# A change to a kernel

A Trainium2 kernel in Tile. Each change is traced through the code before it is run; then its result is given, and at the end why.

## The inputs

From the reference program:

~~~python
D_MODEL = 1024
BATCH = 1
SEQ = 1024
DEPTH = 1
GRID_W = 64
CTX_LEN = 256
N_MIXERS = 2
N_HY_LAYERS = (DEPTH + N_MIXERS - 1) // N_MIXERS
N_ML_LAYERS = DEPTH // N_MIXERS
EPS = 1e-6
SHORT_W = 3
HY_EMB_BANDS = 16
HY_EMB_DIM = 1 + 2 * HY_EMB_BANDS
HY_FILTER_WIDTH = 64
HY_MAX_DECAY = math.log(1e-2) / 0.3
HY_MIN_DECAY = math.log(1e-2) / 1.5
ML_INNER = 2 * D_MODEL
ML_HEADS = 4
ML_HEAD_DIM = ML_INNER // ML_HEADS
ML_QKV_BLOCK = 4
ML_N_BLOCKS = ML_INNER // ML_QKV_BLOCK
ML_CHUNK = 128
ML_NORM_EPS = 1e-5
FFN_HIDDEN = 2816
kernel_name = 'hyena_mlstm_prefix_dit'
~~~

The reference program's inputs, by name, type and shape:

~~~text
x: float32 [1, 1024, 1024]
c: float32 [1, 1024]
ctx: float32 [1, 256, 1024]
c_ctx: float32 [1024]
mod_w: float32 [1, 1024, 6144]
mod_b: float32 [1, 6144]
norm_g: float32 [1, 2, 1024]
final_g: float32 [1024]
hy_w_in: float32 [1, 1024, 3072]
hy_b_in: float32 [1, 3072]
hy_sc_w: float32 [1, 3, 3072]
hy_sc_b: float32 [1, 3072]
hy_f_w1: float32 [1, 33, 64]
hy_f_b1: float32 [1, 64]
hy_f_w2: float32 [1, 64, 64]
hy_f_b2: float32 [1, 64]
hy_f_w3: float32 [1, 64, 64]
hy_f_b3: float32 [1, 64]
hy_f_wout: float32 [1, 64, 2048]
hy_freq: float32 [1, 64]
hy_bias: float32 [1, 1024]
hy_w_out: float32 [1, 1024, 1024]
hy_b_out: float32 [1, 1024]
ml_w_in: float32 [0, 1024, 4096]
ml_conv_w: float32 [0, 3, 2048]
ml_conv_b: float32 [0, 2048]
ml_wq: float32 [0, 512, 4, 4]
ml_wk: float32 [0, 512, 4, 4]
ml_wv: float32 [0, 512, 4, 4]
ml_w_gate: float32 [0, 6144, 16]
ml_b_gate: float32 [0, 16]
ml_norm_w: float32 [0, 2048]
ml_skip: float32 [0, 2048]
ml_w_down: float32 [0, 2048, 1024]
ffn_w_up: float32 [1, 1024, 5632]
ffn_conv_w: float32 [1, 3, 3, 2816]
ffn_conv_b: float32 [1, 2816]
ffn_w_down: float32 [1, 2816, 1024]
~~~

## The kernel

This version passes the check below. Parts that the changes do not touch are left out, as marked.

~~~python
import math
from contextlib import ExitStack
import numpy as np
import concourse.bass as bass
import concourse.tile as tile
from concourse import mybir
from concourse._compat import with_exitstack
F32 = mybir.dt.float32
F32R = mybir.dt.float32r
AF = mybir.ActivationFunctionType
ALU = mybir.AluOpType
PSUM = bass.MemoryType.PSUM
DRAM = bass.MemoryType.DRAM
L = 1024
D = 1024
NF = 2048
FH = 2816
NHT = FH // 128
KT = D // 128
EPS = 1e-6
MAGIC = 12582912.0
C1 = 6.28125
C2 = float(np.float32(2 * math.pi - C1))
PI_LO = 3.1415925
class Kern:
    def __init__(self, ctx, tc, a):
        self.ctx, self.tc, self.nc, self.a = ctx, tc, tc.nc, a
    def pool(self, name, **kw):
        return self.ctx.enter_context(self.tc.tile_pool(name=name, **kw))
    def mm3(self, out, lh, ll, rh, rl, start, stop):
        mm = self.nc.tensor.matmul
        mm(out=out, lhsT=lh, rhs=rh, start=start, stop=False)
        mm(out=out, lhsT=lh, rhs=rl, start=False, stop=False)
        mm(out=out, lhsT=ll, rhs=rh, start=False, stop=stop)
    def split(self, hi, lo, src):
        self.nc.scalar.activation(out=hi, in_=src, func=AF.Copy)
        self.nc.vector.tensor_tensor(out=lo, in0=src, in1=hi.bitcast(F32), op=ALU.subtract)
    def bank(self, tag, name):
        return self.ps.tile([128, 512], F32, tag=tag, name=name, bufs=4)
    def run(self):
# ... lines 41 to 48 left out
        with ExitStack() as s1:
            self.fp = s1.enter_context(tc.tile_pool(name="fp", bufs=2))
            s2 = s1.enter_context(ExitStack())
            self.sp = s2.enter_context(tc.tile_pool(name="sp", bufs=1))
            self.filter_loads()
# ... lines 54 to 57 left out
            self.hT = {}
            for ct in (8, 16):
                self.prefetch(self.a["hy_w_in"][ct], f"in{ct}")
            self.filter_late()
            self.first_norm(0)
            self.first_norm(1)
            self.pads = [self.xtile(i, [128, L + 2], f"pad{i}") for i in range(2)]
            for p in self.pads:
                nc.vector.memset(p[:, 0:1], 0.0)
                nc.vector.memset(p[:, L + 1:L + 2], 0.0)
            self.main = self.main_gen()
            self.weave(self.plan1())
            s2.close()
            self.np_ = s1.enter_context(tc.tile_pool(name="np", bufs=1))
            self.weave(self.plan2())
            self.qsplit()
        self.fp = None
        self.op = self.pool("op", bufs=1)
        self.outproj()
        self.ffn_up()
        self.ffn_down()
    def xtile(self, i, shape, name):
        return self.xp.tile(shape, F32, tag=f"x{i}", name=name)
    def weave(self, plan):
        for gens, nmain in plan:
            steps = sum(n for n, _ in gens)
            g = self.chain(gens)
            done = 0
            for m in range(nmain):
                next(self.main)
                want = steps * (m + 1) // nmain
                while done < want:
                    next(g)
                    done += 1
            for _ in g:
                pass
    def chain(self, gens):
        for n, g in gens:
            for _ in range(n):
                if next(g, None) is None:
                    break
                yield 1
    def seq(self, *gs):
        for g in gs:
            yield from g
    def both(self, g, h):
        while True:
            a, b = next(g, None), next(h, None)
            if a is None and b is None:
                return
            yield 1
    def plan1(self):
        return [([(35, self.both(self.kern_gen(), self.slow(2, self.seq(self.mod_gen(2), self.mod_gen(4)))))], 8)]
    def slow(self, n, g):
        for _ in g:
            for _ in range(n):
                yield 1
    def plan2(self):
        return [
            ([(34, self.both(self.kspec_gen(), self.slow(4, self.mod_gen(3)))), (11, self.zfft_a(0))], 4),
            ([(20, self.zfft_b(0))], 4),
            ([(11, self.zfft_a(1)), (20, self.zfft_b(1))], 5),
            ([(11, self.gate_gen(0))], 2),
            ([(11, self.gate_gen(1))], 1),
        ]
    def consts(self):
        nc, a, cp = self.nc, self.a, self.cp
        self.ones = cp.tile([128, 128], F32, name="ones")
        nc.vector.memset(self.ones, 1.0)
        self.cvec = self.vec("c", [128, KT], nc.sync)
        self.scl = cp.tile([128, KT], F32, name="scl")
        nc.scalar.activation(out=self.scl, in_=self.cvec, func=AF.Silu)
        self.mshift = {ch: cp.tile([128, KT], F32, name=f"mod{ch}") for ch in (0, 1, 3, 4)}
        self.invn = cp.tile([128, KT], F32, name="invn")
        dr = self.dr
        self.dk = dr.tile([16, 128, D], F32, name="dk")
        self.kd = dr.tile([16, 128, D], F32, name="kd")
        self.dz = [dr.tile([16, 128, 512], F32, name=f"dz{h}") for h in range(2)]
        self.dd = [dr.tile([16, 128, 512], F32, name=f"dd{h}") for h in range(2)]
        self.du = dr.tile([NHT, 128, L], F32, name="du")
        self.dg = [dr.tile([128, D], F32, name=f"dg{i}") for i in range(2)]
    def vec(self, name, shape, eng):
        t = self.cp.tile(shape, F32, name="v_" + name)
        eng.dma_start(out=t, in_=self.a[name])
        return t
    def more_consts(self):
        nc, a, cp = self.nc, self.a, self.cp
        self.ident = self.vec("eye", [128, 128], nc.scalar)
        self.modb = self.vec("mod_b", [128, 6, KT], nc.scalar)
        self.ng = self.vec("norm_g", [128, 2, KT], nc.scalar)
        self.b_in = self.vec("hy_b_in", [128, 24], nc.gpsimd)
        self.sc_w = self.vec("hy_sc_w", [128, 24, 3], nc.gpsimd)
# ... lines 150 to 152 left out
        self.aih = cp.tile([128, 64], F32R, name="aih")
        self.ail = cp.tile([128, 64], F32R, name="ail")
        nc.gpsimd.dma_start(out=self.aih, in_=a["k_ai"][0])
        nc.gpsimd.dma_start(out=self.ail, in_=a["k_ai"][1])
    def htile(self, k, th, hl, name, dt=F32R):
        return self.hp.tile([128, 512], dt, tag=f"h{hl}{k}_{th}", name=name)
    def ftile(self, tag, name, dt=F32, bufs=3):
        return self.fp.tile([128, 512], dt, tag=tag, name=name, bufs=bufs)
    def filter_loads(self):
        nc, a, sp = self.nc, self.a, self.sp
        fw = self.fp.tile([128, 512], F32, tag="az", name="fw", bufs=1)
        nc.vector.memset(fw, 0.0)
        self.fw = [fw[0:66 if i == 0 else 128, 128 * i:128 * i + 128] for i in range(3)]
        self.pos = [self.ftile("kii", f"pos{h}", bufs=2) for h in range(2)]
        self.fv = sp.tile([128, 4], F32, name="fv")
# ... lines 168 to 175 left out
    def filter_late(self):
        nc, a, sp = self.nc, self.a, self.sp
        wo = self.wp.tile([128, D], F32, tag="raw", name="wo", bufs=3)
        nc.sync.dma_start(out=wo[0:64], in_=a["hy_f_wout"][:, 0:D])
        nc.sync.dma_start(out=wo[64:128], in_=a["hy_f_wout"][:, D:2 * D])
        self.woh = sp.tile([128, D], F32R, name="woh")
        self.wol = sp.tile([128, D], F32R, name="wol")
# ... lines 183 to 185 left out
        self.delta = sp.tile([128, D], F32, name="delta")
        nc.sync.dma_start(out=self.delta, in_=a["k_delta"].broadcast_to([128, D]))
        self.tneg = sp.tile([128, 16], F32, name="tneg")
        nc.sync.dma_start(out=self.tneg, in_=a["k_tneg"])
        self.akh = sp.tile([128, 128], F32R, name="akh")
        self.akl = sp.tile([128, 128], F32R, name="akl")
        nc.gpsimd.dma_start(out=self.akh, in_=a["k_a"][0])
        nc.gpsimd.dma_start(out=self.akl, in_=a["k_a"][1])
    def filter_mlp(self):
        nc, a, sp = self.nc, self.a, self.sp
        fv = self.fv
        self.s_h = sp.tile([128, 16, 128], F32R, name="s_h")
        self.s_l = sp.tile([128, 16, 128], F32R, name="s_l")
        zero = sp.tile([64, 1024], F32, tag="kacc", name="zero")
# ... lines 200 to 204 left out
        fb = self.cp.tile([128, 3], F32, name="fb")
        nc.vector.tensor_scalar(out=fb, in0=fv[:, 0:3], scalar1=fv[:, 3:4], scalar2=None, op0=ALU.mult)
        cur = [self.pos[hf][0:66] for hf in range(2)]
        for ly, w in enumerate(self.fw):
            for hf in range(2):
                p = self.bank("ax", f"mlp{hf}{ly}")
                nc.tensor.matmul(out=p, lhsT=w, rhs=cur[hf], start=True, stop=True)
                pre = self.ftile("r", f"pre{hf}{ly}")
                nc.scalar.activation(out=pre, in_=p, func=AF.Identity, scale=fv[:, 3:4], bias=fb[:, ly:ly + 1])
                n = self.ftile("o", f"n{hf}{ly}")
                nc.vector.tensor_scalar(out=n, in0=pre, scalar1=1.0 / (2 * math.pi), scalar2=MAGIC, op0=ALU.mult, op1=ALU.add)
                nc.vector.tensor_scalar(out=n, in0=n, scalar1=MAGIC, scalar2=None, op0=ALU.subtract)
                for c in (C1, C2):
                    nc.vector.scalar_tensor_tensor(out=pre, in0=n, scalar=-c, in1=pre, op0=ALU.mult, op1=ALU.add)
                nc.vector.tensor_scalar(out=pre, in0=pre, scalar1=PI_LO, scalar2=-PI_LO, op0=ALU.min, op1=ALU.max)
                h = self.ftile("t1", f"hs{hf}{ly}", bufs=2)
                nc.scalar.activation(out=h, in_=pre, func=AF.Sin)
                cur[hf] = h
        for hf in range(2):
            hv = cur[hf].rearrange("p (n i s) -> p n i s", n=8, i=16)
            for g in range(2):
# ... lines 226 to 228 left out
                dl = self.s_l[pr, :, o:o + 32].rearrange("p i (n s) -> p n i s", n=8)
                nc.scalar.activation(out=dh, in_=hv[pr], func=AF.Copy)
                nc.vector.tensor_tensor(out=dl, in0=hv[pr], in1=dh.bitcast(F32), op=ALU.subtract)
    def mod_gen(self, ch):
        nc, a = self.nc, self.a
        acc = [self.ftile("kii", f"macc{ch}{h}", bufs=2) for h in range(2)] if self.fp else [self.op.tile([128, 512], F32, tag="ot", name=f"macc{ch}{h}", bufs=2) for h in range(2)]
        for kt in range(KT):
            w = self.wp.tile([128, D], F32, tag="raw", name=f"mw{ch}_{kt}", bufs=3)
            nc.sync.dma_start(out=w, in_=a["mod_w"][kt * 128:kt * 128 + 128, ch * D:ch * D + D])
            for h in range(2):
                wv = w[:, h * 512:h * 512 + 512]
                if kt == 0:
                    nc.vector.tensor_scalar(out=acc[h], in0=wv, scalar1=self.scl[:, 0:1], scalar2=None, op0=ALU.mult)
                else:
                    nc.vector.scalar_tensor_tensor(out=acc[h], in0=wv, scalar=self.scl[:, kt:kt + 1], in1=acc[h], op0=ALU.mult, op1=ALU.add)
            if kt == KT - 1:
                if ch in (3, 4):
                    p = self.bank("ax", f"mv{ch}")
                    for j in range(KT):
                        nc.tensor.matmul(out=p[:, j:j + 1], lhsT=acc[j // 4][:, j % 4 * 128:j % 4 * 128 + 128], rhs=self.ones[:, 0:1], start=True, stop=True)
                    self.mod_fin(ch, p)
                else:
                    self.mod_row(ch, acc)
            yield 1
    def mod_fin(self, ch, p):
        nc = self.nc
        t = self.mshift[ch]
        nc.vector.tensor_tensor(out=t, in0=p[:, 0:KT], in1=self.modb[:, ch], op=ALU.add)
        if ch in (1, 4):
            nc.vector.scalar_tensor_tensor(out=t, in0=t, scalar=1.0, in1=self.ng[:, ch // 4], op0=ALU.add, op1=ALU.mult)
    def mod_row(self, ch, acc):
        nc = self.nc
        for h in range(2):
            b = self.ftile("r", f"mrow{ch}{h}") if self.fp else self.op.tile([128, 512], F32, tag="nt", name=f"mrow{ch}{h}", bufs=2)
            nc.sync.dma_start(out=b[0:1], in_=self.a["mod_b_row"][:, ch * D + h * 512:ch * D + h * 512 + 512])
            nc.vector.tensor_tensor(out=acc[h][0:1], in0=acc[h][0:1], in1=b[0:1], op=ALU.add)
            p = self.bank("ax", f"mr{ch}{h}")
            nc.tensor.matmul(out=p, lhsT=self.ones, rhs=acc[h], start=True, stop=True)
            if ch == 5:
                nc.scalar.activation(out=self.g2[:, h * 512:h * 512 + 512], in_=p, func=AF.Copy)
                continue
            o = self.ftile("o", f"mro{ch}{h}")
            nc.scalar.activation(out=o, in_=p, func=AF.Copy)
            nc.sync.dma_start(out=self.dg[0][:, h * 512:h * 512 + 512], in_=o)
    def mods_start(self):
        nc, a = self.nc, self.a
        ND = 2
        for ch in (1, 0):
            ps = [self.bank("mm", f"ms{ch}{h}") for h in range(2)]
            acc = [self.ftile("hl"[h], f"msa{ch}{h}") for h in range(2)]
            for kt in range(KT):
                for h in range(2):
                    wv = self.msw[ch, kt, h]
                    if kt == 0:
                        nc.vector.tensor_scalar(out=acc[h], in0=wv, scalar1=self.scl[:, 0:1], scalar2=None, op0=ALU.mult)
                    elif kt < ND:
                        nc.vector.scalar_tensor_tensor(out=acc[h], in0=wv, scalar=self.scl[:, kt:kt + 1], in1=acc[h], op0=ALU.mult, op1=ALU.add)
                    else:
                        nc.tensor.matmul(out=ps[h][0:1], lhsT=self.scl[:, kt:kt + 1], rhs=wv, start=kt == ND, stop=kt == KT - 1)
                    if kt == ND + 1:
                        nc.tensor.matmul(out=ps[h][0:1], lhsT=self.ones[:, 0:1], rhs=acc[h], start=False, stop=False)
            p = self.bank("ax", f"mv{ch}")
            for h in range(2):
                row = self.ftile("krr", f"mrow{ch}{h}", bufs=2)
                nc.vector.tensor_copy(out=row[0:1], in_=ps[h][0:1])
                for j in range(4):
                    nc.tensor.matmul(out=p[:, h * 4 + j:h * 4 + j + 1], lhsT=row[0:1, j * 128:j * 128 + 128], rhs=self.ones[0:1, 0:1], start=True, stop=True)
            self.mod_fin(ch, p)
    def rstd(self, ss, n, name):
        nc, cp = self.nc, self.cp
        v = cp.tile([128, n], F32, tag="rs_v", name=name + "v", bufs=2)
        nc.vector.tensor_scalar(out=v, in0=ss, scalar1=1.0 / D, scalar2=EPS, op0=ALU.mult, op1=ALU.add)
        r = cp.tile([128, n], F32, tag="rs_r", name=name + "r", bufs=2)
        nc.scalar.activation(out=r, in_=v, func=AF.Sqrt)
        nc.vector.reciprocal(out=r, in_=r)
        t = cp.tile([128, n], F32, tag="rs_t", name=name + "t", bufs=2)
        nc.vector.tensor_tensor(out=t, in0=r, in1=r, op=ALU.mult)
        nc.vector.tensor_tensor(out=t, in0=t, in1=v, op=ALU.mult)
        nc.vector.tensor_scalar(out=t, in0=t, scalar1=-0.5, scalar2=1.5, op0=ALU.mult, op1=ALU.add)
        nc.vector.tensor_tensor(out=r, in0=r, in1=t, op=ALU.mult)
        return r
    def norm_T(self, xs, g, sh, dst, junk, tmpf, name):
        nc, cp = self.nc, self.cp
        ss = cp.tile([128, 4], F32, tag="ss", name=name + "ss", bufs=2)
        for j, (x, _) in enumerate(xs):
            nc.scalar.activation(out=junk(), in_=x, func=AF.Square, accum_out=ss[:, j:j + 1])
        r = self.rstd(ss, 4, name)
        for j, (x, xn) in enumerate(xs):
            nc.vector.tensor_scalar(out=xn, in0=x, scalar1=r[:, j:j + 1], scalar2=None, op0=ALU.mult)
        for kt in range(KT):
            p = self.bank("ax", f"{name}p{kt}")
            for j, (_, xn) in enumerate(xs):
                nc.tensor.transpose(out=p[:, j * 128:j * 128 + 128], in_=xn[:, kt * 128:kt * 128 + 128], identity=self.ident)
            t = tmpf(f"{name}t{kt}")
            if kt % 2 == 0:
                nc.scalar.activation(out=t, in_=p, func=AF.Identity, scale=g[:, kt:kt + 1], bias=sh[:, kt:kt + 1])
            else:
                nc.vector.tensor_scalar(out=t, in0=p, scalar1=g[:, kt:kt + 1], scalar2=sh[:, kt:kt + 1], op0=ALU.mult, op1=ALU.add)
            h, l = dst(kt)
            self.split(h, l, t)
    def first_loads(self):
# ... lines 330 to 336 left out
        for ch in (1, 0):
            for kt in range(KT):
                for h in range(2):
                    w = self.htile(n // 4, n % 4 // 2, "hl"[n % 2], f"mw{ch}_{kt}{h}", F32)
# ... lines 341 to 344 left out
            if ch == 1:
                for t in range(4):
                    nc.sync.dma_start(out=self.xin[t], in_=a["x"][t * 128:t * 128 + 128])
    def first_norm(self, th):
        nc, a = self.nc, self.a
        xt = self.xin[th * 4:th * 4 + 4]
        def dst(kt):
            h = self.htile(kt, th, "h", f"hTh{kt}_{th}")
            l = self.htile(kt, th, "l", f"hTl{kt}_{th}")
            self.hT[kt, th] = (h, l)
            return h, l
        def junk():
            return self.sp.tile([128, D], F32, tag="kacc", name="junk")
        self.norm_T([(xt[j], xt[j]) for j in range(4)], self.mshift[1], self.mshift[0], dst, junk,
                    lambda n: self.ftile("r", n), f"n1{th}")
    def pipe(self, stages, items):
        items = list(items)
        state = {}
        for t in range(len(items) + len(stages) - 1):
            for j in range(len(stages) - 1, -1, -1):
                if 0 <= t - j < len(items):
                    it = items[t - j]
                    stages[j](it, state.setdefault(it, {}))
            yield 1
    def kern_gen(self):
        nc, a = self.nc, self.a
        acc = self.sp.tile([128, D], F32, tag="kacc", name="kacc")
        def s0(it, d):
            i, hf = it
            cs = slice(hf * 512, hf * 512 + 512)
            d["p"] = p = self.bank("ax", f"kp{i}{hf}")
            self.mm3(p, self.s_h[:, i], self.s_l[:, i], self.woh[:, cs], self.wol[:, cs], True, True)
            d["dec"] = dec = self.ftile("zs", f"dec{i}{hf}", bufs=2)
            nc.scalar.activation(out=dec, in_=self.delta[:, cs], func=AF.Exp, scale=self.tneg[:, i:i + 1])
        def s1(it, d):
            i, hf = it
            cs = slice(hf * 512, hf * 512 + 512)
            d["kn"] = kn = self.ftile("t1", f"kn{i}{hf}", bufs=2)
            nc.vector.tensor_tensor(out=kn, in0=d["p"], in1=d["dec"], op=ALU.mult)
            if i == 15:
                nc.scalar.activation(out=acc[:, cs], in_=kn, func=AF.Abs)
            else:
                ab = self.ftile("krr", f"ab{i}{hf}", bufs=2)
                nc.scalar.activation(out=ab, in_=kn, func=AF.Abs)
                nc.vector.tensor_tensor(out=acc[:, cs], in0=acc[:, cs], in1=ab, op=ALU.add)
            if i == 0:
                pn = self.bank("ax", f"pn{hf}")
                nc.tensor.matmul(out=pn[0:1, :], lhsT=self.ones[:, 0:1], rhs=acc[:, cs], start=True, stop=True)
                row = self.ftile("r", f"brow{hf}")
                nc.sync.dma_start(out=row[0:1], in_=a["hy_bias"][:, cs])
                nc.vector.tensor_tensor(out=row[0:1], in0=pn[0:1, :], in1=row[0:1], op=ALU.mult)
                nc.vector.tensor_tensor(out=kn[0:1, :], in0=kn[0:1, :], in1=row[0:1], op=ALU.add)
                pc = self.bank("ax", f"pc{hf}")
                for j in range(4):
                    nc.tensor.matmul(out=pc[:, j:j + 1], lhsT=acc[:, hf * 512 + j * 128:hf * 512 + j * 128 + 128], rhs=self.ones[:, 0:1], start=True, stop=True)
                nc.vector.reciprocal(out=self.invn[:, hf * 4:hf * 4 + 4], in_=pc[:, 0:4])
        def s2(it, d):
            i, hf = it
            h = self.ftile("h", f"kh{i}{hf}", F32R)
            l = self.ftile("l", f"kl{i}{hf}", F32R)
            self.split(h, l, d["kn"])
            d["p2"] = p2 = self.bank("ax", f"ka{i}{hf}")
            self.mm3(p2, self.akh, self.akl, h, l, True, True)
        def s3(it, d):
            i, hf = it
            o = self.ftile("o", f"ko{i}{hf}")
            nc.scalar.activation(out=o, in_=d["p2"], func=AF.Copy)
            nc.sync.dma_start(out=self.dk[:, i * 8:i * 8 + 8, hf * 512:hf * 512 + 512], in_=o)
        yield from self.pipe([s0, s1, s2, s3], [(i, hf) for i in range(15, -1, -1) for hf in range(2)])
    def bmat(self, name, k2):
        b = self.fp.tile([128, 256], F32R, tag="bm", name=f"{name}{k2}", bufs=4)
        self.nc.gpsimd.dma_start(out=b, in_=self.a[name][k2])
        return b[:, 0:128], b[:, 128:256]
    def kspec_gen(self):
        nc = self.nc
        bm = {}
        def s0(it, d):
            k2, hf = it
            if hf == 0:
                bm[k2] = self.bmat("k_b", k2)
            d["r"] = r = self.ftile("r", f"kr{k2}{hf}")
            nc.sync.dma_start(out=r, in_=self.dk[k2, :, hf * 512:hf * 512 + 512])
        def s1(it, d):
            k2, hf = it
            h = self.ftile("h", f"krh{k2}{hf}", F32R)
            l = self.ftile("l", f"krl{k2}{hf}", F32R)
            self.split(h, l, d["r"])
            d["p"] = p = self.bank("ax", f"ks{k2}{hf}")
            self.mm3(p, *bm[k2], h, l, True, True)
        def s2(it, d):
            k2, hf = it
            o = self.ftile("o", f"kso{k2}{hf}")
            nc.scalar.activation(out=o, in_=d["p"], func=AF.Copy)
            nc.sync.dma_start(out=self.kd[k2, :, hf * 512:hf * 512 + 512], in_=o)
        yield from self.pipe([s0, s1, s2], [(k2, hf) for k2 in range(16) for hf in range(2)])
    def wtile(self, src, name, shape3=None):
        nc = self.nc
        raw = self.wp.tile([128, D], F32, tag="raw", name="wr" + name, bufs=3)
        nc.sync.dma_start(out=raw if shape3 is None else raw.rearrange("p (a b) -> p a b", a=shape3), in_=src)
        h = self.wp.tile([128, D], F32R, tag="wh", name="wh" + name, bufs=2)
        l = self.wp.tile([128, D], F32R, tag="wl", name="wl" + name, bufs=2)
        return raw, h, l
    pre = {}
    def prefetch(self, src, name):
        if name not in self.pre:
            raw, wh, wl = self.wtile(src, name)
            self.split(wh, wl, raw)
            self.pre[name] = (wh, wl)
        return self.pre[name]
    def proj(self, src, name, tags=("mm", "mm")):
        wh, wl = self.prefetch(src, name)
        del self.pre[name]
        ps = [self.bank(tags[h], f"{name}p{h}") for h in range(2)]
        for h in range(2):
            for kt in range(KT):
                ks = slice(kt * 128, kt * 128 + 128)
                rh, rl = self.hT[kt, h]
                self.mm3(ps[h], wh[:, ks], wl[:, ks], rh, rl, kt == 0, kt == KT - 1)
        return ps
    def inproj(self, ct, out):
        nc = self.nc
        ps = self.proj(self.a["hy_w_in"][ct], f"in{ct}")
        pad = self.pads[self.npad % 2]
        self.npad += 1
        for h in range(2):
            nc.scalar.activation(out=pad[:, 1 + h * 512:513 + h * 512], in_=ps[h], func=AF.Identity, bias=self.b_in[:, ct:ct + 1])
        w = self.sc_w
        nc.scalar.activation(out=out, in_=pad[:, 1:L + 1], func=AF.Identity, scale=w[:, ct, 1:2], bias=self.sc_b[:, ct:ct + 1])
        nc.vector.scalar_tensor_tensor(out=out, in0=pad[:, 0:L], scalar=w[:, ct, 0:1], in1=out, op0=ALU.mult, op1=ALU.add)
        nc.vector.scalar_tensor_tensor(out=out, in0=pad[:, 2:L + 2], scalar=w[:, ct, 2:3], in1=out, op0=ALU.mult, op1=ALU.add)
    npad = 0
    def main_gen(self):
        nc = self.nc
        self.zq = {}
        self.x0 = {}
        for ct in range(8):
            x1 = self.xtile(2, [128, L], f"x1_{ct}")
            self.inproj(8 + ct, x1)
            yield 1
            v = self.xtile(3, [128, L], f"v_{ct}")
            self.inproj(16 + ct, v)
            if ct < 4:
                z = self.xtile(4 + ct, [128, 8, 16, 8], f"zq{ct}")
            else:
                z = self.np_.tile([128, 8, 16, 8], F32, tag=f"z{ct % 4}", name=f"zq{ct}")
            nc.vector.tensor_tensor(out=z.rearrange("p q n r -> p n q r"),
                                    in0=x1.rearrange("p (n q r) -> p n q r", n=16, q=8),
                                    in1=v.rearrange("p (n q r) -> p n q r", n=16, q=8), op=ALU.mult)
            self.zq[ct] = z
            yield 1
        for ct in range(8):
            if ct < 4:
                self.x0[ct] = self.np_.tile([128, L], F32, tag=f"g{ct}", name=f"x0_{ct}")
            else:
                self.x0[ct] = self.xtile(ct, [128, L], f"x0_{ct}")
            self.inproj(ct, self.x0[ct])
            yield 1
    def zfft_a(self, hf):
        nc, a = self.nc, self.a
        az = self.fp.tile([128, 512], F32R, tag="az", name=f"az{hf}", bufs=1)
        nc.gpsimd.dma_start(out=az, in_=a["k_az"])
        def s0(q, d):
            d["pt"] = pt = self.bank("ax", f"zt{hf}{q}")
            for j in range(4):
                nc.tensor.transpose(out=pt[:, j * 128:j * 128 + 128], in_=self.zq[hf * 4 + j][:, q].rearrange("p n r -> p (n r)"), identity=self.ident)
        def s1(q, d):
            d["h"] = self.ftile("h", f"zh{hf}{q}", F32R)
            d["l"] = self.ftile("l", f"zl{hf}{q}", F32R)
            self.split(d["h"], d["l"], d["pt"])
        def s2(q, d):
            for m in range(2):
                d[m] = p = self.bank("ax", f"za{hf}{q}{m}")
                self.mm3(p, az[:, m * 128:m * 128 + 128], az[:, 256 + m * 128:384 + m * 128], d["h"], d["l"], True, True)
        def s3(q, d):
            for m in range(2):
                o = self.ftile("o", f"zo{hf}{q}{m}")
                nc.scalar.activation(out=o, in_=d[m], func=AF.Copy)
                i = 2 * q + m
                nc.sync.dma_start(out=self.dz[hf][:, i * 8:i * 8 + 8], in_=o)
        yield from self.pipe([s0, s1, s2, s3], range(8))
    def zfft_b(self, hf):
        nc, a = self.nc, self.a
        cs = slice(hf * 512, hf * 512 + 512)
        def s0(k2, d):
            n = f"{hf}{k2}"
            d["b"] = self.bmat("k_b", k2)
            d["bi"] = self.bmat("k_bi", k2)
            d["r"] = r = self.ftile("r", "zr" + n)
            nc.sync.dma_start(out=r, in_=self.dz[hf][k2])
            d["krr"] = krr = self.ftile("krr", "krr" + n, bufs=2)
            d["kii"] = kii = self.ftile("kii", "kii" + n, bufs=2)
            for g in range(2):
                nc.sync.dma_start(out=krr[64 * g:64 * g + 64], in_=self.kd[k2, 0:64, cs])
                nc.sync.dma_start(out=kii[64 * g:64 * g + 64], in_=self.kd[k2, 64:128, cs])
            if k2 == 0:
                nc.sync.dma_start(out=krr[64:65], in_=self.kd[0, 64:65, cs])
                nc.vector.memset(kii[0:1], 0.0)
                nc.vector.memset(kii[64:65], 0.0)
        def s1(k2, d):
            n = f"{hf}{k2}"
            h = self.ftile("h", "zbh" + n, F32R)
            l = self.ftile("l", "zbl" + n, F32R)
            self.split(h, l, d["r"])
            d["p"] = p = self.bank("ax", "zs" + n)
            self.mm3(p, *d["b"], h, l, True, True)
        def s2(k2, d):
            n = f"{hf}{k2}"
            p = d["p"]
            zs = self.ftile("zs", "zsw" + n, bufs=2)
            nc.scalar.activation(out=zs[0:64], in_=p[64:128], func=AF.Copy, scale=-1.0)
            nc.scalar.activation(out=zs[64:128], in_=p[0:64], func=AF.Copy)
            d["t1"] = t1 = self.ftile("t1", "t1" + n, bufs=2)
            nc.vector.tensor_tensor(out=t1, in0=p, in1=d["krr"], op=ALU.mult)
            nc.vector.tensor_tensor(out=zs, in0=zs, in1=d["kii"], op=ALU.mult)
            nc.vector.tensor_tensor(out=t1, in0=t1, in1=zs, op=ALU.add)
        def s3(k2, d):
            n = f"{hf}{k2}"
            yh = self.ftile("h", "yh" + n, F32R)
            yl = self.ftile("l", "yl" + n, F32R)
            self.split(yh, yl, d["t1"])
            d["p2"] = p2 = self.bank("ax", "zd" + n)
            self.mm3(p2, *d["bi"], yh, yl, True, True)
        def s4(k2, d):
            o = self.ftile("o", f"zdo{hf}{k2}")
            nc.scalar.activation(out=o, in_=d["p2"], func=AF.Copy)
            nc.sync.dma_start(out=self.dd[hf].rearrange("i (k s) c -> i k s c", k=16)[:, k2], in_=o)
        yield from self.pipe([s0, s1, s2, s3, s4], range(16))
    def gate_gen(self, hf):
        nc = self.nc
        def s0(ip, d):
            for j in range(2):
                i = 2 * ip + j
                d["r", j] = r = self.ftile("r", f"gr{hf}{i}")
                nc.sync.dma_start(out=r, in_=self.dd[hf][i])
        def s1(ip, d):
            for j in range(2):
                i = 2 * ip + j
                h = self.ftile("h", f"gh{hf}{i}", F32R)
                l = self.ftile("l", f"gl{hf}{i}", F32R)
                self.split(h, l, d["r", j])
                d["p", j] = p = self.bank("ax", f"gp{hf}{i}")
                self.mm3(p[0:64], self.aih, self.ail, h, l, True, True)
        def s2(ip, d):
            d["y"] = y = self.ftile("t1", f"gy{hf}{ip}", bufs=2)
            for j in range(2):
                nc.scalar.activation(out=y[64 * j:64 * j + 64], in_=d["p", j][0:64], func=AF.Copy)
            d["pt"] = pt = self.bank("ax", f"gt{hf}{ip}")
            for c in range(4):
                nc.tensor.transpose(out=pt[:, c * 128:c * 128 + 128], in_=y[:, c * 128:c * 128 + 128], identity=self.ident)
        def s3(ip, d):
            pt = d["pt"]
            for c in range(4):
                xv = self.x0[hf * 4 + c].rearrange("p (n i r) -> p n i r", n=16, i=8)[:, :, ip]
                nc.vector.tensor_tensor(out=xv, in0=pt[:, c * 128:c * 128 + 128].rearrange("p (r n) -> p n r", n=16), in1=xv, op=ALU.mult)
        yield from self.pipe([s0, s1, s2, s3], range(8))
    def qsplit(self):
        self.q = q = {}
        for ct in range(KT):
            for th in range(2):
                h = self.htile(ct, th, "h", f"qh{ct}_{th}")
                l = self.htile(ct, th, "l", f"ql{ct}_{th}")
                self.split(h, l, self.x0[ct][:, th * 512:th * 512 + 512])
                q[ct, th] = (h, l)
    def outproj(self):
        nc, a, op, q = self.nc, self.a, self.op, self.q
        g1 = op.tile([128, D], F32, tag="bc0", name="g1")
        nc.sync.dma_start(out=g1, in_=self.dg[0])
        g1b = op.tile([128, D], F32, tag="bc1", name="g1b")
        nc.sync.dma_start(out=g1b, in_=a["hy_b_out"].broadcast_to([128, D]))
        nc.vector.tensor_tensor(out=g1b, in0=g1b, in1=g1, op=ALU.mult)
        self.x1 = [self.xtile(t, [128, D], f"x1o_{t}") for t in range(8)]
        h2T = {}
        for th in range(2):
            x1 = self.x1[th * 4:th * 4 + 4]
            for j in range(4):
                t = th * 4 + j
                nc.sync.dma_start(out=x1[j], in_=a["x"][t * 128:t * 128 + 128])
                nc.vector.tensor_tensor(out=x1[j], in0=x1[j], in1=g1b, op=ALU.add)
            for dh in range(2):
                ds = slice(dh * 512, dh * 512 + 512)
                ps = [self.bank("mm" if dh == 0 else "ax", f"op{th}{dh}{j}") for j in range(4)]
                for cp in range(4):
                    src = a["hy_w_out"].rearrange("(j a p) d -> j p a d", a=2, p=128)[cp][:, :, ds]
                    raw, wh, wl = self.wtile(src, f"o{th}{dh}{cp}", 2)
                    for b in range(2):
                        ct = 2 * cp + b
                        bs = slice(b * 512, b * 512 + 512)
                        sc = self.invn[:, ct:ct + 1]
                        nc.scalar.activation(out=wh[:, bs], in_=raw[:, bs], func=AF.Copy, scale=sc)
                        nc.vector.scalar_tensor_tensor(out=wl[:, bs], in0=raw[:, bs], scalar=sc, in1=wh[:, bs].bitcast(F32), op0=ALU.mult, op1=ALU.subtract)
                        qh, ql = q[ct, th]
                        for j in range(4):
                            js = slice(j * 128, j * 128 + 128)
                            self.mm3(ps[j], qh[:, js], ql[:, js], wh[:, bs], wl[:, bs], ct == 0, ct == KT - 1)
                for j in range(4):
                    t = op.tile([128, 512], F32, tag="ot", name=f"ot{th}{dh}{j}", bufs=2)
                    nc.vector.tensor_tensor(out=t, in0=ps[j], in1=g1[:, ds], op=ALU.mult)
                    nc.vector.tensor_tensor(out=x1[j][:, ds], in0=x1[j][:, ds], in1=t, op=ALU.add)
            def dst(kt):
                if th == 0:
                    h = op.tile([128, 512], F32R, tag=f"h2h{kt}", name=f"h2h{kt}_0")
                    l = op.tile([128, 512], F32R, tag=f"h2l{kt}", name=f"h2l{kt}_0")
                else:
                    h = self.htile(kt, 0, "h", f"h2h{kt}_1")
                    l = self.htile(kt, 0, "l", f"h2l{kt}_1")
                h2T[kt, th] = (h, l)
                return h, l
            xn = [op.tile([128, D], F32, tag=f"xn{j}", name=f"xn{th}{j}") for j in range(4)]
            self.norm_T([(x1[j], xn[j]) for j in range(4)], self.mshift[4], self.mshift[3], dst,
                        lambda: op.tile([128, D], F32, tag="junk", name="junk2"),
                        lambda n: op.tile([128, 512], F32, tag="nt", name=n, bufs=2), f"n2{th}")
        self.hT = h2T
    def ffn_up(self):
        nc, a, op = self.nc, self.a, self.op
        pads = [op.tile([128, 18, 66], F32, name=f"fpad{i}", tag=f"fpad{i}") for i in range(2)]
        for p in pads:
            nc.vector.memset(p, 0.0)
        self.g2 = op.tile([128, D], F32, tag="bc0", name="g2")
        mods = self.mod_gen(5)
        for t in range(NHT):
            next(mods, None)
            g = self.proj(a["ffn_w_up"][NHT + t], f"ug{t}")
            pad = pads[t % 2]
            acc = op.tile([128, L], F32, tag=f"xn{t % 2}", name=f"facc{t}")
            for h in range(2):
                nc.scalar.activation(out=pad[:, 1 + 8 * h:9 + 8 * h, 1:65], in_=g[h].rearrange("p (r c) -> p r c", r=8), func=AF.Copy)
            for h in range(2):
                nc.scalar.activation(out=acc[:, h * 512:h * 512 + 512], in_=g[h], func=AF.Identity, scale=self.cw[:, t, 4:5], bias=self.cb[:, t:t + 1])
            av = acc.rearrange("p (r c) -> p r c", r=16)
            for dy in range(3):
                for dx in range(3):
                    if dy == 1 and dx == 1:
                        continue
                    i = dy * 3 + dx
                    nc.vector.scalar_tensor_tensor(out=av, in0=pad[:, dy:dy + 16, dx:dx + 64], scalar=self.cw[:, t, i:i + 1], in1=av, op0=ALU.mult, op1=ALU.add)
            s = op.tile([128, L], F32, tag=f"xn{2 + t % 2}", name=f"fs{t}")
            nc.scalar.activation(out=s, in_=acc, func=AF.Silu)
            aa = self.proj(a["ffn_w_up"][t], f"ua{t}", ("ax", "ax"))
            for h in range(2):
                hs = slice(h * 512, h * 512 + 512)
                nc.vector.tensor_tensor(out=s[:, hs], in0=aa[h], in1=s[:, hs], op=ALU.mult)
            nc.sync.dma_start(out=self.du[t], in_=s)
    def ffn_down(self):
        nc, a, op = self.nc, self.a, self.op
        g2 = self.g2
        fg = op.tile([128, D], F32, tag="bc1", name="fg")
        nc.sync.dma_start(out=fg, in_=a["final_g"].broadcast_to([128, D]))
        for th in range(2):
            ps = [[self.bank("mm" if dh == 0 else "ax", f"dn{th}{j}{dh}") for dh in range(2)] for j in range(4)]
            LAST = 2
            held = []
            for kt in range(NHT):
                raw, wh, wl = self.wtile(a["ffn_w_down"][kt * 128:kt * 128 + 128], f"d{th}{kt}")
                self.split(wh, wl, raw)
                ur = op.tile([128, 512], F32, tag="nt", name=f"ur{th}{kt}", bufs=2)
# ... lines 700 to 706 left out
                for j in range(4):
                    js = slice(j * 128, j * 128 + 128)
                    for dh in range(2):
                        ds = slice(dh * 512, dh * 512 + 512)
                        self.mm3(ps[j][dh], uh[:, js], ul[:, js], wh[:, ds], wl[:, ds], kt == 0, False)
            for j in range(4):
                js = slice(j * 128, j * 128 + 128)
                for kt, uh, ul, wh, wl in held:
                    for dh in range(2):
                        ds = slice(dh * 512, dh * 512 + 512)
                        self.mm3(ps[j][dh], uh[:, js], ul[:, js], wh[:, ds], wl[:, ds], False, kt == NHT - 1)
                self.finish(th, j, ps[j], g2, fg)
    def finish(self, th, j, ps, g2, fg):
        nc, op, cp = self.nc, self.op, self.cp
        n = f"{th}{j}"
        y = op.tile([128, D], F32, tag=f"xn{j % 2}", name="y" + n)
# ... lines 723 to 726 left out
        ss = cp.tile([128, 1], F32, tag="ss1", name="ssf" + n, bufs=2)
        jk = op.tile([128, D], F32, tag="junk", name="jk" + n)
        nc.scalar.activation(out=jk, in_=y, func=AF.Square, accum_out=ss)
        r = self.rstd(ss, 1, "rf" + n)
        o = op.tile([128, D], F32, tag=f"xn{2 + j % 2}", name="of" + n)
# ... lines 732 to 735 left out
def hyena_ffn_kernel(ctx: ExitStack, tc: tile.TileContext, a):
    Kern(ctx, tc, a).run()
def _r12(x):
    m, e = np.frexp(x)
    return np.ldexp(np.rint(m * 4096.0) / 4096.0, e)
def _hilo(x):
    hi = _r12(x)
    lo = _r12(x - hi)
    return hi.astype(np.float32), lo.astype(np.float32)
def _constants():
    p = np.arange(128)
    n2, n1s = p // 4, p % 4
    A = np.zeros((128, 128))
    for k2 in range(16):
# ... lines 750 to 764 left out
    B = np.zeros((16, 128, 128))
    Bi = np.zeros((16, 128, 128))
    for k2 in range(1, 16):
        th = 2 * np.pi * ((n1[:, None] * (k2 + 32 * k1)[None, :]) % NF) / NF
# ... lines 769 to 779 left out
    th = 2 * np.pi * ((n1[:, None] * k[None, :]) % NF) / NF
# ... lines 781 to 834 left out
    def cols(v, n):
        return v.reshape(n, 128).T
# ... lines 837 to 862 left out
def kernel(**inputs):
# ... lines 864 to 872 left out
    for n, v in arrays.items():
        key = f"in_{n}_dram"
        feed[key] = np.ascontiguousarray(v)
        a[n] = nc.dram_tensor(key, v.shape, mybir.dt.from_np(v.dtype), kind="ExternalInput").ap()
    a["out"] = nc.dram_tensor("out_0_dram", (L, D), F32, kind="ExternalOutput").ap()
# ... lines 878 to 882 left out
~~~

## The check

Each version is built for the chip and then run in the instruction-level simulator with its race detector on. The run must end, and the outputs must be finite and agree with the reference within bounds. A version can fail by a data race, a semaphore race, a deadlock, NaN or inf, wrong values, a read of memory that it has not written, or a refusal by the build. The simulator fills memory that was never written with NaN and refuses most reads of bytes that still belong to an earlier tile. Tile gives a tile its slot at its first write; tiles of one tag take their slots in the order in which the code first writes them, while other ready work may be reordered; a deadlock over slots is found when the kernel is built.

## Change 1, to the kernel above

~~~diff
--- before.py
+++ after.py
@@ -79,46 +79,39 @@
     def xtile(self, i, shape, name):
         return self.xp.tile(shape, F32, tag=f"x{i}", name=name)
     def weave(self, plan):
-        for gens, nmain in plan:
-            steps = sum(n for n, _ in gens)
-            g = self.chain(gens)
-            done = 0
+        for nmain, gens in plan:
+            done = [0] * len(gens)
             for m in range(nmain):
                 next(self.main)
-                want = steps * (m + 1) // nmain
-                while done < want:
-                    next(g)
-                    done += 1
-            for _ in g:
-                pass
-    def chain(self, gens):
-        for n, g in gens:
-            for _ in range(n):
-                if next(g, None) is None:
-                    break
-                yield 1
-    def seq(self, *gs):
-        for g in gs:
-            yield from g
-    def both(self, g, h):
-        while True:
-            a, b = next(g, None), next(h, None)
-            if a is None and b is None:
-                return
-            yield 1
+                while True:
+                    lag = [(done[j] + 1) * nmain / n for j, (n, g) in enumerate(gens)]
+                    j = min(range(len(gens)), key=lambda j: lag[j])
+                    if lag[j] > m + 1 + 1e-9:
+                        break
+                    next(gens[j][1], None)
+                    done[j] += 1
+            for _, g in gens:
+                if g not in self.keep:
+                    for _ in g:
+                        pass
+    keep = ()
     def plan1(self):
-        return [([(35, self.both(self.kern_gen(), self.slow(2, self.seq(self.mod_gen(2), self.mod_gen(4)))))], 8)]
-    def slow(self, n, g):
-        for _ in g:
-            for _ in range(n):
-                yield 1
+        kern0, kern1 = self.kern_gen(0), self.kern_gen(1)
+        return [
+            (4, [(19, kern0), (8, self.mod_gen(2))]),
+            (4, [(19, kern1), (18, self.kspec_gen(0)), (8, self.mod_gen(4))]),
+        ]
     def plan2(self):
+        ks = self.kspec_gen(1)
+        g0 = self.gate_gen(0)
+        z1 = self.zfft_b(1)
+        self.keep = (ks, z1, g0)
         return [
-            ([(34, self.both(self.kspec_gen(), self.slow(4, self.mod_gen(3)))), (11, self.zfft_a(0))], 4),
-            ([(20, self.zfft_b(0))], 4),
-            ([(11, self.zfft_a(1)), (20, self.zfft_b(1))], 5),
-            ([(11, self.gate_gen(0))], 2),
-            ([(11, self.gate_gen(1))], 1),
+            (2, [(11, self.zfft_a(0)), (4, ks)]),
+            (6, [(20, self.zfft_b(0)), (14, ks)]),
+            (2, [(11, self.zfft_a(1)), (8, self.mod_gen(3))]),
+            (3, [(12, z1)]),
+            (3, [(8, z1), (11, g0), (6, self.gate_gen(1))]),
         ]
     def consts(self):
         nc, a, cp = self.nc, self.a, self.cp
@@ -366,9 +359,11 @@
                     it = items[t - j]
                     stages[j](it, state.setdefault(it, {}))
             yield 1
-    def kern_gen(self):
+    def kern_gen(self, hf):
         nc, a = self.nc, self.a
-        acc = self.sp.tile([128, D], F32, tag="kacc", name="kacc")
+        if hf == 0:
+            self.kacc = self.sp.tile([128, D], F32, tag="kacc", name="kacc")
+        acc = self.kacc
         def s0(it, d):
             i, hf = it
             cs = slice(hf * 512, hf * 512 + 512)
@@ -410,18 +405,16 @@
             o = self.ftile("o", f"ko{i}{hf}")
             nc.scalar.activation(out=o, in_=d["p2"], func=AF.Copy)
             nc.sync.dma_start(out=self.dk[:, i * 8:i * 8 + 8, hf * 512:hf * 512 + 512], in_=o)
-        yield from self.pipe([s0, s1, s2, s3], [(i, hf) for i in range(15, -1, -1) for hf in range(2)])
+        yield from self.pipe([s0, s1, s2, s3], [(i, hf) for i in range(15, -1, -1)])
     def bmat(self, name, k2):
         b = self.fp.tile([128, 256], F32R, tag="bm", name=f"{name}{k2}", bufs=4)
         self.nc.gpsimd.dma_start(out=b, in_=self.a[name][k2])
         return b[:, 0:128], b[:, 128:256]
-    def kspec_gen(self):
+    def kspec_gen(self, hf):
         nc = self.nc
-        bm = {}
         def s0(it, d):
             k2, hf = it
-            if hf == 0:
-                bm[k2] = self.bmat("k_b", k2)
+            d["bm"] = self.bmat("k_b", k2)
             d["r"] = r = self.ftile("r", f"kr{k2}{hf}")
             nc.sync.dma_start(out=r, in_=self.dk[k2, :, hf * 512:hf * 512 + 512])
         def s1(it, d):
@@ -430,13 +423,13 @@
             l = self.ftile("l", f"krl{k2}{hf}", F32R)
             self.split(h, l, d["r"])
             d["p"] = p = self.bank("ax", f"ks{k2}{hf}")
-            self.mm3(p, *bm[k2], h, l, True, True)
+            self.mm3(p, *d["bm"], h, l, True, True)
         def s2(it, d):
             k2, hf = it
             o = self.ftile("o", f"kso{k2}{hf}")
             nc.scalar.activation(out=o, in_=d["p"], func=AF.Copy)
             nc.sync.dma_start(out=self.kd[k2, :, hf * 512:hf * 512 + 512], in_=o)
-        yield from self.pipe([s0, s1, s2], [(k2, hf) for k2 in range(16) for hf in range(2)])
+        yield from self.pipe([s0, s1, s2], [(k2, hf) for k2 in range(16)])
     def wtile(self, src, name, shape3=None):
         nc = self.nc
         raw = self.wp.tile([128, D], F32, tag="raw", name="wr" + name, bufs=3)
@@ -591,16 +584,26 @@
             d["pt"] = pt = self.bank("ax", f"gt{hf}{ip}")
             for c in range(4):
                 nc.tensor.transpose(out=pt[:, c * 128:c * 128 + 128], in_=y[:, c * 128:c * 128 + 128], identity=self.ident)
+        if hf == 1:
+            self.y1 = [self.np_.tile([128, L], F32, tag=f"z{c}", name=f"y1_{c}") for c in range(4)]
         def s3(ip, d):
             pt = d["pt"]
+            if hf == 1:
+                for c in range(4):
+                    yv = self.y1[c].rearrange("p (n i r) -> p n i r", n=16, i=8)[:, :, ip]
+                    nc.scalar.activation(out=yv, in_=pt[:, c * 128:c * 128 + 128].rearrange("p (r n) -> p n r", n=16), func=AF.Copy)
+                return
             for c in range(4):
                 xv = self.x0[hf * 4 + c].rearrange("p (n i r) -> p n i r", n=16, i=8)[:, :, ip]
                 nc.vector.tensor_tensor(out=xv, in0=pt[:, c * 128:c * 128 + 128].rearrange("p (r n) -> p n r", n=16), in1=xv, op=ALU.mult)
         yield from self.pipe([s0, s1, s2, s3], range(8))
     def qsplit(self):
+        nc = self.nc
         self.q = q = {}
-        for ct in range(KT):
-            for th in range(2):
+        for ct in range(4, 8):
+            nc.vector.tensor_tensor(out=self.x0[ct], in0=self.x0[ct], in1=self.y1[ct - 4], op=ALU.mult)
+        for th in range(2):
+            for ct in range(KT):
                 h = self.htile(ct, th, "h", f"qh{ct}_{th}")
                 l = self.htile(ct, th, "l", f"ql{ct}_{th}")
                 self.split(h, l, self.x0[ct][:, th * 512:th * 512 + 512])
~~~

### Trace

1. The diff, hunk by hunk.
 - `weave`: plan entries become `(nmain, gens)`. Each generator has its own step count, the next one stepped is the one with the smallest `(done[j]+1)*nmain/n`, and generators in `self.keep` are not drained.
 - `chain`, `seq`, `both` and `slow` go.
 - `plan1`: two stages of 4 main steps. `kern_gen` is split by half, `kspec_gen(0)` moves here.
 - `plan2`: five stages of 2, 6, 2, 3, 3. `ks`, `z1`, `g0` are kept.
 - `kern_gen(hf)`: accumulator in `self.kacc`, tag `kacc`, 16 items.
 - `kspec_gen(hf)`: one `bm` load per item, tag `bm` (4 slots), 16 items.
 - `gate_gen(1)`: results go to new tiles `y1`, tags `z0..z3` of `np_`.
 - `qsplit`: multiplies `x0[4..7]` by `y1`, loop order th outside ct.

2. Step counts. `pipe` yields items + stages - 1: kern 16+3 = 19, kspec 16+2 = 18, `zfft_a` 11, `zfft_b` 20, gate 11, mod 8. At m = nmain-1 the break needs (done+1)*nmain/n > nmain, so exactly n steps are done. `ks` gets 4+14 = 18 and `z1` gets 12+8 = 20, `g0` 11: all complete although never drained. `gate_gen(1)` gets 6, and the drain gives the other 5. Main steps: 4+4+2+6+2+3+3 = 24, against 16+8 yields of `main_gen`. Counts agree.

3. Accumulator. Does the second half read columns nobody wrote? `kern0` allocates `self.kacc` at its first `next`, and `kern1` first runs a stage later. Item i = 15 writes `acc[:, cs]` by Abs before any add, and the i = 0 matmuls read `acc[:, cs]` and `hf * 512 + j * 128`, its own half only. `invn[:, hf*4:hf*4+4]` is likewise per half. The tile remains live through `kern1`, and nothing else asks for `kacc` after it. Closed.

4. `dk` and `kd`. `kspec_gen(0)` reads `self.dk[k2, :, 0:512]`, all i, so it needs every item of `kern0`. `kern0` receives its 19 steps in stage one and is drained there (`keep = ()`). `kern1` writes columns 512 and up, disjoint. `ks` (half 1) starts in `plan2`, after `kern1`. `zfft_b(0)` reads `kd[..., 0:512]`, written wholly in plan1; `z1` reads the other half in stage four, after `ks` reached 18 steps in stage two. Every one of these DRAM reads follows its writes in code order, so the tracker has an edge to draw. Closed.

5. `zq` and `x0`. `zfft_a(0)` needs `zq[0..3]`: 8 main steps in plan1. `zfft_a(1)` needs `zq[4..7]`: 8 more in stages one and two. `x0_4` takes tag `x4` in stage four, the tile of `zq0`, whose last reader is `zfft_a(0)` in stage one. `g0` writes `x0[0..3]`, made by main steps 17 to 20, which end in stage four. `y1` takes `z0..z3` after `zfft_a(1)` has been drained, 4 KiB per partition both before and after. `qsplit` reads `x0[4..7]` after main step 24. Closed.

6. Slots of `bm` in stage two. After one `zfft_b` step four are live: `b_t`, `bi_t`, `bi_{t-1}`, `bi_{t-2}`; `ks` adds a fifth against 4 slots. Does that lock? The lag order is z(.3), k(.43), z(.6), k(.86), z(.9), z(1.2), k(1.29). The `ks` load waits for the next z step's s3, which reads `bi_{t-2}`, already loaded; a waiting `bi` is freed by the next k step's s1 or the next z step's s3. Each such reader needs only `h`/`l` and `ax` slots whose holders read loaded matrices. It waits, with no cycle found on those first trips.

7. `ax`, `r` and `t1` in stage five. Three pipes share 4 banks, 3 `r` and 2 `t1`. By lag the order is g(.27), z(.375), G(.5), g(.55), z(.75), g(.82), G(1.0), g(1.09), z(1.125). G's first `r` waits for g's first, freed by g's next s1. Later g's second bank waits for the earlier `pt`, freed by s3, which writes only `x0`; G's two banks then take those freed by g's `y`. A `t1` slot needed by z comes after the z split to `h`, where a third slot is free. No cycle appears on the trips followed, though it is tight, and the scheduler could still fail here.

8. `kii` holders: `mod_gen(4)` and `mod_gen(2)` run in separate stages; `mod_gen(3)` runs beside `zfft_a(1)`, which uses no `kii`. Two slots suffice.

9. `dd[1]` in stage five: are its bytes all written before `gate_gen(1)` loads them? Writer, in `zfft_b` s4: `out=self.dd[hf].rearrange("i (k s) c -> i k s c", k=16)[:, k2]`. Item k2 fills rows 8*k2..8*k2+7 of all 16 planes. Reader, in gate s0: `in_=self.dd[hf][i]`, all 128 rows. So the first load needs all sixteen items.
 After stage four `z1` has 12 steps, t = 0..11; s4 ran for k2 = t-4 = 0..7, rows 0..63. In stage five, nmain = 3 and m = 0: first lags are g0 3/11 = 0.273, z1 3/8 = 0.375, gate1 3/6 = 0.5, all below 1. Order: g0, z1 (t = 12, k2 = 8, rows 64..71), then gate1 step one. Its s0 for ip = 0 loads `dd[1][0]` and `dd[1][1]`, rows 72..127 not yet written.

10. Can the scheduler mend it? The tracker orders accesses by the code's order: the s4 stores of k2 = 9..15 come after this load and become writes following a read. The load needs only the earlier stores. `dd` is a private DRAM tile with no other writer, so rows 72..127 hold fill. gate1's second step, lag 1.0, loads planes 2 and 3 with z1 at two stage-five steps (lags .375, .75), again incomplete. The last z1 step has lag 3.0, so all six planned steps but perhaps the last load early.

11. Operands of the new lines: the `Copy` activation from PSUM to SBUF fp32 is legal for ScalarE, and the transposed views match in shape (n 16, r 8). The `qsplit` multiply is SBUF only, same partitions. Nothing arises.

12. Weighing. The possible fault is a slot cycle in stage five, unproved. The certain one is the early load of `dd[1]`: half-filled planes in DRAM on any schedule. The forecast is a failure for reading memory never written, with NaN as its other face.

Verdict before the run: it reads memory that it has not written, or goes out of bounds (chance of passing: 3 in 100).

### Result

The version produced NaN or inf.

~~~text
NonfiniteError: dd1_88 has 28672 nan elements, 43.75%
~~~

## Trying a fix

Step 9 found it. `dd1_88` is a tile of `self.dd[1]`, each plane 128 by 512; rows 72..127 are 56 * 512 = 28672 elements, 43.75% of the plane that the first load of `gate_gen(1)` reads. All eight remaining `z1` steps must precede that load.

~~~diff
--- before.py
+++ after.py
@@ -112,5 +112,6 @@
             (2, [(11, self.zfft_a(1)), (8, self.mod_gen(3))]),
             (3, [(12, z1)]),
-            (3, [(8, z1), (11, g0), (6, self.gate_gen(1))]),
+            (2, [(8, z1), (7, g0)]),
+            (1, [(4, g0), (6, self.gate_gen(1))]),
         ]
     def consts(self):
~~~

`z1` reaches 12 + 8 = 20 steps before `gate_gen(1)` first runs, so every row of `dd[1]` is stored ahead of its loads. `g0` still gets 7 + 4 = 11 steps, and main steps still total 24. The new risk is two gate pipes alternating over 3 `r` slots and 4 `ax` banks; the waits followed end in `s3`, `s2` or `s1` of the other pipe. The failing version built with a denser mix. Chance of passing: 88 in 100.

The patched version passed the check.

The run confirms that finishing `z1` before the first step of `gate_gen(1)` is enough in the simulator; the patched version was not run on a chip. The patch cures the fault. It gives up the overlap of `gate_gen(1)` with `z1` and confines that gate's planned steps to one main step. An alternative, not run, is to shift all eight remaining `z1` steps into stage four, so that `dd[1]` is complete before stage five starts.

## Why change 1 failed

The deciding rule is Tile's: the tracker orders accesses as the code writes them, and the missing stores of `self.dd[1]` follow the load there, so no dependency can make the load wait for them.

The kernel before the change kept the order by finishing all 20 steps of `zfft_b(1)` before either gate.

By the code a chip would be harmed too: whatever those rows held would enter the output. Not run.

The trace in hindsight. Steps 9 and 10 decided it and hold. The result came as NaN, which step 12 named only as the "other face" of the unwritten read.

The closing remark of step 10 can be sharpened: the loads of `gate_gen(1)`'s steps one to five, two in each step, are early, and those of its sixth step are complete, because `z1` stands first in the list and `min` takes it first at lag 3.0.

The `bm` doubt of step 6 is settled, since the patched version keeps that stage and passes. Step 7 rested on a partial walk. The patched version never runs three pipes together in a gate stage, so that mix is tested only by the failing version, which was built and reached execution. A deadlock over slots is found at the build, so the slot cycle that steps 7 and 12 left open did not occur.

To carry over. When a schedule interleaves generators that meet through a tile, count the producer's finished items at each of the consumer's loads, the first above all, and compare the axis each store fills with the axis each load spans.
